# A change to a kernel

A Trainium2 kernel in raw Bass. Each change is traced through the code before it is run; then its result is given, and at the end why.

## The inputs

From the reference program:

~~~python
D_MODEL = 2048
BATCH = 1
SEQ = 256
DEPTH = 1
MEM_LEN = 256
GRID_W = 64
N_MIXERS = 4
GROUP_W = D_MODEL // N_MIXERS
ML_HEADS = 4
ML_DH = GROUP_W // ML_HEADS
ML_CHUNK = 64
ML_CONV = 3
HG_HEADS = 4
HG_DK = GROUP_W // HG_HEADS
HG_CHUNK = 16
FN_GROUPS = 4
FN_CH = GROUP_W // FN_GROUPS
NA_HEADS = 8
NA_DH = GROUP_W // NA_HEADS
NA_KH = 8
NA_KW = 16
XA_HEADS = 4
XA_DH = D_MODEL // XA_HEADS
MOE_GROUPS = 4
MOE_PER_GROUP = 8
MOE_EXPERTS = MOE_GROUPS * MOE_PER_GROUP
MOE_TOPK = 2
MOE_FF = D_MODEL // 4
MOE_BLOCK = 128
EPS = 1e-6
F32 = jnp.float32
IN_SIZES = (GROUP_W, GROUP_W, GROUP_W, GROUP_W, 4 * ML_HEADS,
            GROUP_W, GROUP_W, GROUP_W, GROUP_W, GROUP_W,
            GROUP_W,
            GROUP_W, GROUP_W, GROUP_W)
IN_W = 13 * GROUP_W + 4 * ML_HEADS
kernel_name = 'hybrid_parallel_heads_hmoe_encoder'
_drawn_inputs = setup_inputs
def setup_inputs(seed: int = 0) -> dict:
    key = jax.random.key(seed)
    ks = jax.random.split(key, 24)
    nrm = lambda k, shape, scale: jax.random.normal(k, shape, F32) * scale
    gain = lambda k, shape: 1.0 + 0.02 * jax.random.normal(k, shape, F32)
    gate_base = jnp.tile(jnp.concatenate([jnp.zeros((ML_HEADS,), F32), jnp.linspace(3.0, 6.0, ML_HEADS, dtype=F32)]), 2)
    dsc = D_MODEL ** -0.5
    return {
        'x': nrm(ks[0], (BATCH, SEQ, D_MODEL), 1.0),
        'mem': nrm(ks[1], (BATCH, MEM_LEN, D_MODEL), 1.0),
        'norm_mix': gain(ks[2], (DEPTH, D_MODEL)),
        'norm_cross': gain(ks[3], (DEPTH, D_MODEL)),
        'norm_ffn': gain(ks[4], (DEPTH, D_MODEL)),
        'norm_final': gain(ks[5], (D_MODEL,)),
        'norm_mem': gain(ks[6], (D_MODEL,)),
        'w_in': nrm(ks[7], (DEPTH, D_MODEL, IN_W), dsc),
        'mlstm_conv': nrm(ks[8], (DEPTH, ML_CONV, 2 * GROUP_W), ML_CONV ** -0.5),
        'mlstm_gate_bias': gate_base[None, :] + nrm(ks[9], (DEPTH, 4 * ML_HEADS), 0.1),
        'hgrn_lower_bound': nrm(ks[10], (DEPTH, GROUP_W), 0.1),
        'na_rpb': nrm(ks[11], (DEPTH, NA_HEADS, 2 * NA_KH - 1, 2 * NA_KW - 1), 0.05),
        'group_gain': gain(ks[12], (DEPTH, D_MODEL)),
        'w_out': nrm(ks[13], (DEPTH, D_MODEL, D_MODEL), dsc),
        'xa_wq': nrm(ks[14], (DEPTH, D_MODEL, D_MODEL), dsc),
        'xa_wk': nrm(ks[15], (DEPTH, D_MODEL, D_MODEL), dsc),
        'xa_wv': nrm(ks[16], (DEPTH, D_MODEL, D_MODEL), dsc),
        'xa_wo': nrm(ks[17], (DEPTH, D_MODEL, D_MODEL), dsc),
        'moe_router_group': nrm(ks[18], (DEPTH, D_MODEL, MOE_GROUPS), dsc),
        'moe_router_expert': nrm(ks[19], (DEPTH, D_MODEL, MOE_EXPERTS), dsc),
        'moe_w1': nrm(ks[20], (DEPTH, MOE_EXPERTS, D_MODEL, MOE_FF), dsc),
        'moe_w3': nrm(ks[21], (DEPTH, MOE_EXPERTS, D_MODEL, MOE_FF), dsc),
        'moe_w2': nrm(ks[22], (DEPTH, MOE_EXPERTS, MOE_FF, D_MODEL), MOE_FF ** -0.5),
    }
def setup_inputs(seed=0):
    import zlib
    import numpy as np
    out = dict(_drawn_inputs(seed))
    spreads = {}
    factors = {'norm_cross': 8.0, 'norm_final': 7.543, 'norm_mem': 8.0, 'na_rpb': 2.695, 'norm_ffn': 8.0}
    for name, (base, spread) in spreads.items():
        noise = np.random.default_rng([zlib.crc32(name.encode()), seed]).standard_normal(out[name].shape)
        drawn = base * np.exp(spread * noise) if base else spread * noise
        out[name] = jnp.asarray(drawn.astype(out[name].dtype))
    for name, factor in factors.items():
        out[name] = (out[name] * factor).astype(out[name].dtype)
    return out
~~~

## The kernel

This version passes the check below. Parts that the changes do not touch are left out, as marked.

~~~python
from contextlib import ExitStack
import numpy as np
import concourse.bass as bass
from concourse import mybir
ALU = mybir.AluOpType
ACT = mybir.ActivationFunctionType
AX = mybir.AxisListType
F32 = mybir.dt.float32
I32 = mybir.dt.int32
U32 = mybir.dt.uint32
U8 = mybir.dt.uint8
F32R = mybir.dt.float32r
P = 128
D = 2048
KT = D // P
T = 256
NT = T // P
GW = 512
NH = 4
CH = 4
# ... lines 21 to 23 left out
NE = 32
NG = 4
PG = NE // NG
ECH = 4
UNIT = 2
IN_PARTS = (10, 11)
LAST = ((0, 512), (512, 512), (1024, 512), (1536, 256), (1792, 256))
# ... lines 31 to 33 left out
EPS = 1e-6
GRID_W = 64
NA_H = 8
NA_D = 64
# ... lines 38 to 44 left out
W_IN = [
# ... lines 46 to 57 left out
TURN_BANK = (4, 7, 5, 6)
# ... lines 59 to 81 left out
    before = (c[:, None] < c[None, :]) * 1.0
# ... lines 83 to 118 left out
def load_order():
    order = []
# ... lines 121 to 149 left out
def program(nc, ins, out, dbg=None):
    dbg = dbg or {}
    with ExitStack() as ctx:
# ... lines 153 to 157 left out
        arena = Arena(sb("arena", [P, 202 * 256]))
        extra = Arena(sb("extra", [P, 16 * 256]))
        def at_r(name, kib, shape):
            return nc.alloc_sbuf_tensor_at(name, shape, F32R, offset=base + int(kib * 1024))
# ... lines 162 to 166 left out
        st = sb("stats", [P, 64])
        hmask = sb("hmask", [P, 2 * (HG_LEVELS - 1) * P], U8).rearrange("p (d l t) -> p d l t", d=2, t=P)
        ps = ctx.enter_context(nc.psum_tensor("ps", [P, 8, 512], F32))
# ... lines 170 to 173 left out
        split = {G_IN: (at_r("x_hi", 64, [P, KT, T]), at_r("x_lo", 48, [P, KT, T])),
# ... lines 175 to 177 left out
                 G_XO: (at_r("o_hi", 136, [P, KT, T]), at_r("o_lo", 64, [P, KT, T]))}
        xT = arena(48, KT, T)
        mem = arena(144.25, NT, D)
        y = arena(80, NT, D)
        kT = arena(64, KT, T)
        x0 = arena(112, NT, D)
        x_t, mem_t = arena(80, KT, T), arena(80, KT, T)
        squared = arena(160.25, D)
        v = arena(112, NT, D)
# ... lines 187 to 190 left out
        for n in ("mo", "hq", "hff", "hfb", "hi", "hg", "fu", "nq", "nk", "nv"):
            a_form = n in ("mo", "hi", "hg", "nv")
# ... lines 193 to 223 left out
        htmp = [arena(180.25, NH, T), arena(184.25, NH, T)]
        hone = arena(188.25, T)
        nbias = [arena(189.25, 2, T), arena(191.25, 2, T)]
        ns, npr, npt = arena(148.25, 2, T), arena(150.25, 2, T), arena(152.25, 2, NT, P)
        qT = arena(80, KT, T)
# ... lines 229 to 237 stand in the diff
        sg, hT = arena(201.5, ECH, EB), arena(201, ECH, EB)
        up_ev = arena(52, 2, FF)
        wr = arena(101.5, KT, 36)
        rt = arena(97.5, 1024)
        routec = arena(96, 2 * P + 3 * EB + 2)
        before, ones = routec[:, 0:P], routec[:, P:2 * P]
# ... lines 244 to 259 left out
        assert r_at[0] >= 512
        rank1, weight = small(NE, NT), small(NE, NT)
        count, blocks, blk_in, blk_at, rtmp = [small(NE) for _ in range(5)]
        egrp, gsum, ggate, vdif, w0, w1, negm, over_rank = [small(NT) for _ in range(8)]
# ... lines 264 to 277 stand in the diff
            return unit_of[(n, m, first)] % len(slot_kib) if isinstance(n, int) and n < NE else last_units[(m, first)]
        def piece(n, m, i, many=1):
            kib = slot_kib[slot_of(n, m, i)] + 8 * (i % UNIT)
            home, kib = (arena, kib) if kib < 202 else (extra, kib - 202)
            return home(kib, many * ECH, FF) if m < 2 else home(kib, many, D) if many > 1 else home(kib, D)
        def last_weights(b):
            w = LAST[b][1]
# ... lines 285 to 291 stand in the diff
            if len(shape) == 2:
                return vv.rearrange("p (a b) -> p a b", b=shape[1])
            if len(shape) == 3:
                return vv.rearrange("p (a b c) -> p a b c", b=shape[1], c=shape[2])
            return vv
        S = {}
        for n in ["xt_in0", "xt_in1", "x0_in", "x_in", "mem_in", "mem_t_in", "front_in", "cmix_in", "cdft_in", "cmask_in", "wg_in",
                  "bias_in0", "bias_in1", "wr_in", "fgain_in", "out_done",
# ... lines 300 to 303 left out
                  "ml_w", "ml_sw", "ml_pv", "ml_den", "ml_y", "fn_pe", "fn_act", "fn_dve", "yv_mo", "yv_sq", "yv_dve", "yv_ln", "yv_exp",
                  "hp_act", "hp_dve", "h_sub", "h_exp", "h_mulq", "h_mulk", "h_pe", "h_cp", "h_o", "h_oev",
                  "na_s", "na_m", "na_max", "na_p", "na_r", "na_t", "na_tev", "na_o", "na_y", "y_done",
                  "xs_pe", "xs_max", "xs_p", "xs_diag", "xs_t", "xs_tev", "xs_o", "xs_oa", "xs_od",
# ... lines 308 to 314 stand in the diff
        block = ctx.enter_context(nc.Block())
        w_src = {G_WK: "xa_wk", G_WV: "xa_wv", G_WO: "w_out", G_WQ: "xa_wq", G_XO: "xa_wo"}
        g1, g3, g2 = ins["moe_w1"][0], ins["moe_w3"][0], ins["moe_w2"][0]
        def split_chunk(g, i):
            return g * NCH + i, w_hi[0 if g < G_WO else 1]
        def dense_chunk(g, i):
            if g < G_IN:
                w, c0 = ins["w_in"][0], W_IN[g][2]
            else:
                base = G_IN + 4 * ((g - G_IN) // 4)
                w, c0 = ins[w_src[base]][0], 512 * (g - base)
            return w[i * CH * P:(i + 1) * CH * P, c0:c0 + 512].rearrange("(c p) n -> p c n", p=P)
        def of_expert(w, e):
            return w[e] if isinstance(e, int) else w[bass.ds(e, 1)].rearrange("a k n -> (a k) n")
        def expert_rows(e, m, i, many):
            if m < 2:
                return of_expert((g1, g3)[m], e).rearrange("(p k) n -> p k n", k=KT)[:, ECH * i:ECH * (i + many), :]
            rows_ = of_expert(g2, e).rearrange("(p c) d -> p c d", c=ECH)
            return rows_[:, i:i + many, :] if many > 1 else rows_[:, i, :]
        @block.sync
        def _(sp):
# ... lines 336 to 364 left out
            used = ("up_used0", "up_used1", "dn_used")
            def load_unit(at):
                n, m, i = order[at]
                parts, many = (2, 1) if at in IN_PARTS else (1, UNIT)
                for k in range(parts):
                    if at >= len(slot_kib):
                        was_n, was_m, was_i = order[at - len(slot_kib)]
                        sp.wait_ge(S[used[was_m]], was_n * ECH + was_i + (k + 1 if parts == 2 else UNIT))
                    sp.dma_start(piece(n, m, i + k, many), expert_rows(n, m, i + k, many)).then_inc(s_slot[at % len(slot_kib)], 16)
            def load_over(e, n):
                sp.wait_ge(S["dn_used"], n * ECH - ECH)
                sp.wait_ge(S["last_dn"], len(LAST))
                for m in range(3):
                    for i in range(0, ECH, UNIT):
                        sp.dma_start(piece(n, m, i, UNIT), expert_rows(e, m, i, UNIT)).then_inc(s_slot[slot_of(n, m, i)], 16)
# ... lines 380 to 383 left out
                load_dense(g)
            with nc.allow_non_contiguous_dma(reason="router columns"):
                sp.dma_start(wr[:, :, 0:NG], ins["moe_router_group"][0].rearrange("(c p) n -> p c n", p=P)).then_inc(S["wr_in"], 16)
                sp.dma_start(wr[:, :, NG:], ins["moe_router_expert"][0].rearrange("(c p) n -> p c n", p=P)).then_inc(S["wr_in"], 16)
# ... lines 388 to 404 stand in the diff
                if at >= len(order) - 2:
                    was_n, was_m, was_i = order[at - len(slot_kib)]
                    sp.wait_ge(S[used[was_m]], was_n * ECH + was_i + UNIT)
# ... lines 408 to 414 stand in the diff
                    sp.wait_ge(S["fin_dve"], k * NT + (j + 1))
                    sp.wait_ge(S["fin_act"], k * NT + (j + 1))
                    sp.dma_start(out[0, j * P:(j + 1) * P, :], hg[:, j, :]).then_inc(S["out_done"], 16)
            sp.wait_ge(S["tab_dve"], 1)
# ... lines 419 to 427 left out
        def _(pool):
# ... lines 429 to 440 left out
            def gained(j):
                nc.gpsimd.tensor_tensor(hg[:, j, 0:1024], h[:, j, 0:1024], fgain[:, 0:1024], ALU.mult).then_inc(S["f_gain"], 1)
            pool.wait_ge(S["fgain_in"], 16)
            for j in range(NT):
                pool.wait_ge(S["last_add"], NT + j + 1)
# ... lines 446 to 448 left out
            with pool.Fori(0, OVB) as b:
                with pool.If(b < nov):
                    for q in (0, 2):
                        pool.wait_ge(S["c_add"], b * 4 + (4 * (NE - 1) + q + 1))
                        gained(DONE[q][1])
        @block.tensor
        def _(pe):
            mm = nc.tensor.matmul
            def turn(n, src, part=range(KT // 2)):
                for kk in part:
                    if kk >= 2:
                        pe.wait_ge(S["tp_act" if kk % 2 == 0 else "tp_dve"], kk // 2)
                    o_ = bank(4 + kk % 2, 2, NT, P)
# ... lines 462 to 466 left out
            def turn_split(n, src, part=range(KT // 2)):
                for kk in part:
# ... lines 469 to 472 left out
                    o_ = bank(TURN_BANK[kk % 4], 2, NT, P)
# ... lines 474 to 485 left out
            def dense_split(g, feature_major, act, part=range(NCH)):
                b0 = 2 * (g % 2)
                a_hi, a_lo = act
                for i in part:
# ... lines 490 to 493 left out
                    for c in range(CH):
# ... lines 495 to 498 left out
                        if feature_major:
                            for n in range(4):
                                o_ = ps[:, b0 + n // 2, (n % 2) * T:(n % 2 + 1) * T]
# ... lines 502 to 505 left out
                        else:
                            for j in range(NT):
                                o_, rows_ = ps[:, b0 + j, :], slice(j * P, (j + 1) * P)
# ... lines 509 to 550 left out
            def ml_values(hd):
                for w in range(2):
# ... lines 553 to 556 left out
                    o_ = bank(7 if w == 0 else 5, NT, P + 1)
# ... lines 558 to 619 left out
            for s in range(2 * HG_LEVELS):
# ... lines 621 to 629 left out
                for hd in range(NH):
                    if lev < HG_LEVELS - 2:
                        for u in range(NT):
                            for half in range(2):
                                own = slice(half * 64, half * 64 + 64)
                                t_ = qk[:, hd, u * P + half * 64:u * P + half * 64 + 64]
                                last = mm(bank(b0 + u, NH, P)[own, hd, own], t_, t_, start=True, stop=True)
                    elif lev < HG_LEVELS - 1:
                        for u in range(NT):
                            t_ = qk[:, hd, u * P:(u + 1) * P]
# ... lines 640 to 753 left out
            def last_stream(j, i):
                g, (a_hi, a_lo) = G_XO + 3, split[G_XO]
                n_split, hi_ring = split_chunk(g, i)
                o_, rows_ = ps[:, 2 * (g % 2) + j, :], slice(j * P, (j + 1) * P)
# ... lines 758 to 791 left out
            for n in range(4):
# ... lines 793 to 802 left out
                elif n < 3:
# ... lines 804 to 813 left out
            o_ = bank(7, 3, NE)
            for at, left, j, first, done in ((0, before, 0, True, True), (1, before, 1, True, False), (1, ones, 0, False, True),
                                             (2, ones, 0, True, False), (2, ones, 1, False, True)):
                for own in HALVES:
                    last = mm(o_[own, at, :], left[:, own], hit[:, j, :], start=first, stop=done)
            last.then_inc(S["r_pe"], 1)
            def gather(n):
# ... lines 821 to 823 left out
                elif isinstance(n, int) and n == 1:
                    pe.wait_ge(S["xe_dve"], 1)
                else:
                    pe.wait_ge(S["pick_all"], n - 1 if isinstance(n, int) else n)
# ... lines 828 to 831 left out
            def rank_rows(n):
                if not isinstance(n, int):
                    pe.wait_ge(S["xe_dve"], n + 1)
                elif n + 1 < NE:
                    pe.wait_ge(S["xe_dve"], n + 2)
                else:
                    pe.wait_ge(S["pick_all"], n)
                for j in range(NT):
                    of = rank1[:, n, j:j + 1] if isinstance(n, int) else over_rank[:, j:j + 1]
                    last = mm(ps[:, 5, j * P:(j + 1) * P], of.to_broadcast([P, P]), ident, start=True, stop=True)
# ... lines 842 to 856 stand in the diff
                last.then_inc(S["up_used0" if m == 0 else "up_used1"], 1)
            def sums(n):
                if not (isinstance(n, int) and n == 0):
                    pe.wait_ge(S["e_h"], n)
                for m in range(2):
                    pe.wait_ge(S["ev_g" if m == 0 else "ev_u"], n + 1)
                    for c in range(ECH):
                        for own in HALVES:
                            last = mm(bank(2 + m, ECH, EB)[own, c, :], up_ev[:, m, c * P + own.start:c * P + own.stop], stack,
                                      start=True, stop=True)
                    last.then_inc(S["sum_g" if m == 0 else "sum_u"], 1)
            def down(n, i):
                if i == 0:
                    pe.wait_ge(S["e_h"], n + 1)
# ... lines 871 to 877 stand in the diff
                last.then_inc(S["dn_used"], 1)
            def comb(n, q, b0=6, behind=0, at=None):
                u, j = (q // 2, q % 2) if at is None else at
                if q == 0:
                    pe.wait_ge(S["pick_all"], n + 1)
                    pe.wait_ge(S["ev_lo"], n + 1 if isinstance(n, int) else n)
                if not isinstance(n, int):
                    pe.wait_ge(S["c_add"], n * 4 + (q - behind - 4))
                elif 4 * n + q > behind:
                    pe.wait_ge(S["c_add"], n * 4 + (q - behind))
                for part in (d_hi, d_lo):
                    for b in range(2):
                        rows_ = slice(EB * (2 * u + b), EB * (2 * u + b + 1))
                        last = mm(ps[:, b0 + b, :], pick[rows_, j * P:(j + 1) * P], part[rows_, :],
                                  start=(part is d_hi), stop=(part is d_lo))
                last.then_inc(S["c_pe"], 1)
            def products(n):
                sums(n)
                rank_rows(n)
                for i in range(ECH):
                    down(n, i)
            def block_n(n, back, par, then=True, counts=False):
# ... lines 900 to 906 left out
                for i in range(ECH):
# ... lines 908 to 910 left out
                for i in range(ECH):
# ... lines 912 to 915 left out
                products(n)
                for q in range(4):
                    comb(n, q, 6 - 6 * (q % 2), 1, DONE[q])
            gather(0)
            block_n(0, None, 0)
# ... lines 921 to 935 stand in the diff
                last.then_inc(S["last_dn"], 1)
# ... lines 937 to 951 stand in the diff
            for b in range(1, len(LAST)):
                last_products(b)
                for j in range(NT):
                    last_comb(b - 1, j)
            for j in range(NT):
                last_comb(len(LAST) - 1, j)
            pe.wait_ge(S["tab_dve"], 1)
            nov = pe.value_load(table[0:1, 96:97], min_val=0, max_val=OVB)
            with pe.Fori(0, OVB) as b:
                with pe.If(b < nov):
                    pe.wait_ge(S["c_add"], b * 4 + (4 * NE - 4))
                    pe.wait_ge(S["last_add"], NT * len(LAST))
# ... lines 964 to 967 left out
        def _(act):
            fn = nc.scalar.activation
            steps, calls = [0], [0]
            def step(ins_):
                steps[0] += 1
                ins_.then_inc(S["act_step"], 1)
                act.wait_ge(S["act_step"], steps[0])
            def sqrt_table():
                fn(st[:, 60:61], ident[:, 0:1], ACT.Sqrt)
            def exp_table():
                fn(st[:, 60:61], ident[:, 0:1], ACT.Exp)
            def squares(src, to):
                sqrt_table()
                step(fn(to, src[:, 0, :], ACT.Square, accum_out=st[:, 0:1]))
                fn(to, src[:, 1, :], ACT.Square, accum_out=st[:, 1:2]).then_inc(S["sq_act"], 1)
            def rsqrt(w):
                calls[0] += 1
                act.wait_ge(S["var_dve"], calls[0])
                fn(st[:, 16:16 + w], st[:, 8:8 + w], ACT.Sqrt).then_inc(S["rs_act"], 1)
            def turned(n, dst, gain, part=range(KT // 2)):
                for kk in part[::2]:
                    act.wait_ge(S["tp_pe"], n * (KT // 2) + kk + 1)
                    for u in range(2):
                        k = 2 * kk + u
                        last = fn(dst[:, k, :], ps[:, 4 + kk % 2, u * T:(u + 1) * T], ACT.Copy, scale=cols[:, gain * KT + k:gain * KT + k + 1])
                    last.then_inc(S["tp_act"], 1)
            def turned_hi(n, dst, gain, part=range(KT // 2)):
                for kk in part:
                    act.wait_ge(S["ts_pe"], n * (KT // 2) + kk + 1)
                    for u in range(2):
                        k = 2 * kk + u
                        last = fn(dst[:, k, :], ps[:, TURN_BANK[kk % 4], u * T:(u + 1) * T], ACT.Copy, scale=cols[:, gain * KT + k:gain * KT + k + 1])
# ... lines 1000 to 1005 left out
            def high(g, part):
                for i in part:
# ... lines 1008 to 1011 left out
                    for u in range(2):
                        fn(hi_ring[(2 * n + u) % 4][:], ring_a[i][:, 2 * u:2 * u + 2, :], ACT.Copy).then_inc(S["w_hi"], 1)
            def dense_out(g, dst, scale=1.0):
# ... lines 1015 to 1017 left out
                fn(dst, ps[:, 2 * (g % 2), :] if len(dst.shape) == 2 else bank(2 * (g % 2), NH, P), ACT.Copy, scale=scale).then_inc(S["proj_a"], 1)
# ... lines 1019 to 1069 left out
            def memory_hi(part):
                for n in part:
                    act.wait_ge(S["m_gain"], n + 1)
                    fn(split["mem"][0][:, CH * n:CH * (n + 1), :], mem_t[:, CH * n:CH * (n + 1), :], ACT.Copy).then_inc(S["m_hi"], 1)
            gates_f = [flat(buf[name]) for name in ("hff", "hfb")]
            for g in range(G_IN + 1):
# ... lines 1076 to 1100 left out
                if g == G_IN - 1:
                    memory_hi((2, 3))
                    act.wait_ge(S["fn_pe"], 1)
                    fn(fa[:, 0].rearrange("p g c n -> p (g c n)"), flat(ps[:, 4:6, :]), ACT.Copy).then_inc(S["fn_act"], 1)
                    high(g, (2,))
                    act.wait_ge(S["yv_mo"], 1)
                    for j in range(NT):
                        fn(ysq[:, j, :], yml[:, j, :], ACT.Square, accum_out=st[:, j:j + 1]).then_inc(S["yv_sq"], 1)
# ... lines 1109 to 1119 left out
                    fn(yfn[:, 0, :], ps[:, 6, :], ACT.Copy).then_inc(S["fn_act"], 1)
# ... lines 1121 to 1123 left out
                    for j in range(NT):
                        fn(ysq[:, j, :], yfn[:, j, :], ACT.Square, accum_out=st[:, 2 + j:3 + j]).then_inc(S["yv_sq"], 1)
# ... lines 1126 to 1147 left out
            fn(y[:, 0, GW:2 * GW], ps[:, 4, :], ACT.Copy).then_inc(S["h_oev"], 1)
            for m in range(NA_H // 2 * NT):
# ... lines 1150 to 1155 left out
                for u in range(2):
                    fn(npr[:, u, :], ns[:, u, :], ACT.Exp, bias=st[:, 52 + u:53 + u], accum_out=st[:, 54 + u:55 + u]).then_inc(S["na_p"], 1)
# ... lines 1158 to 1162 left out
                fn(npt.rearrange("p u s t -> p (u s t)"), ps[:, 5, :], ACT.Copy).then_inc(S["na_tev"], 1)
# ... lines 1164 to 1194 left out
            def xa_exp(hd):
# ... lines 1196 to 1198 left out
                for j in range(NT):
                    fn(xp[hd][:, j, :], bank(4 + hd, NT, T)[:, j, :], ACT.Exp, bias=st[:, 52 + j:53 + j], scale=st[:, 62 + j:63 + j],
                       accum_out=st[:, 54 + j:55 + j]).then_inc(S["xs_p"], 1)
            def xa_turned(hd):
                act.wait_ge(S["xs_t"], hd + 1)
                fn(flat(xpt[hd]), ps[:, 4 + hd, :], ACT.Copy).then_inc(S["xs_tev"], 1)
            def xa_out_hi(hd):
                b0 = 2 - 2 * (hd % 2)
                act.wait_ge(S["xs_o"], hd + 1)
                fn(split[G_XO][0][:, 4 * hd:4 * hd + 4, :].rearrange("p c t -> p (c t)"), flat(ps[:, b0:b0 + 2, :]), ACT.Copy).then_inc(S["xs_oa"], 1)
# ... lines 1209 to 1228 left out
            def part_square(n, j):
                fn(arena(200, 512), h[:, j, GW * n:GW * (n + 1)], ACT.Square, accum_out=st[:, 44 + 4 * j + n:45 + 4 * j + n]).then_inc(S["sq_part"], 1)
# ... lines 1231 to 1250 left out
            def root_of(j):
                calls[0] += 1
                act.wait_ge(S["var_dve"], calls[0])
                fn(st[:, 16 + j:17 + j], st[:, 8 + j:9 + j], ACT.Sqrt).then_inc(S["rs_act"], 1)
            def normalised(j):
                act.wait_ge(S["rms_dve"], 2 + j)
                fn(hn[:, j, :], h[:, j, :], ACT.Copy, scale=st[:, 40 + j:41 + j]).then_inc(S["hn_act"], 1)
# ... lines 1258 to 1272 left out
            for j in range(NT):
                step(fn(gexp, logit[:, j, 0:NG], ACT.Exp, bias=negm[:, j:j + 1], scale=st[:, 40 + j:41 + j], accum_out=gsum[:, j:j + 1]))
            act.wait_ge(S["r_dve"], 3)
            fn(vdif, vdif, ACT.Exp).then_inc(S["r_act"], 1)
            def up_out(n, m):
                act.wait_ge(S["up_used0" if m == 0 else "up_used1"], n * ECH + ECH)
                if not (isinstance(n, int) and n == 0):
                    act.wait_ge(S["sum_g" if m == 0 else "sum_u"], n)
                fn(up_ev[:, m, :].rearrange("p (c q) -> p c q", c=ECH), ps[:, m, :].rearrange("p (q c) -> p c q", c=ECH), ACT.Copy).then_inc(S["ev_g" if m == 0 else "ev_u"], 1)
            def silu(n):
# ... lines 1283 to 1285 left out
                fn(flat(sg), flat(bank(2, ECH, EB)), ACT.Silu).then_inc(S["e_sg"], 1)
            def down_out():
                fn(d_hi[:], ps[:, 4, :], ACT.Copy).then_inc(S["ev_d"], 1)
            def block_n(n, back):
                if back is not None:
                    silu(back)
                if back is not None:
                    act.wait_ge(S["dn_used"], back * ECH + ECH)
                    if not (isinstance(back, int) and back == 0):
                        act.wait_ge(S["c_pe"], back * 4)
# ... lines 1296 to 1298 left out
            def root(j, k):
                act.wait_ge(S["f_var"], k * NT + (j + 1))
                fn(st[:, 16 + j:17 + j], st[:, 8 + j:9 + j], ACT.Sqrt).then_inc(S["f_root"], 1)
            def scaled(j, k):
                act.wait_ge(S["f_inv"], k * NT + (j + 1))
                act.wait_ge(S["f_gain"], k * NT + (j + 1))
                fn(hg[:, j, 0:1024], hg[:, j, 0:1024], ACT.Copy, scale=st[:, 24 + j:25 + j]).then_inc(S["fin_act"], 1)
# ... lines 1306 to 1333 stand in the diff
                sqrt_table()
                act.wait_ge(S["dn_used"], n * ECH)
                act.wait_ge(S["c_pe"], n * 4 - 4)
                act.wait_ge(S["last_pe"], NT * len(LAST))
                down_out()
                def square(q):
                    u, j = DONE[q]
                    act.wait_ge(S["c_add"], n * 4 + (q - 3))
                    if q == 0:
                        act.wait_ge(S["f_root"], k * NT)
                    else:
                        act.wait_ge(S["f_sq"], k * 4 + (q - 4))
                    fn(sq_out, h[:, j, 1024 * u:1024 * (u + 1)], ACT.Square, accum_out=st[:, 44 + q:45 + q]).then_inc(S["f_sq"], 1)
                square(0)
                square(1)
                root(0, k)
# ... lines 1350 to 1352 left out
                root(1, k)
# ... lines 1354 to 1364 left out
            with act.Fori(0, OVB) as b:
                with act.If(b < nov):
# ... lines 1367 to 1370 left out
                    fn(st[:, 60:61], ident[:, 0:1], ACT.Copy)
        @block.vector
        def _(dve):
            V = nc.vector
            steps, calls, norms = [0], [0], [0]
            def step(ins_):
                steps[0] += 1
                ins_.then_inc(S["dve_step"], 1)
                dve.wait_ge(S["dve_step"], steps[0])
            def rsqrt(w, inv):
                calls[0] += 1
                ss, var, root, r, t_ = st[:, 0:w], st[:, 8:8 + w], st[:, 16:16 + w], st[:, 24:24 + w], st[:, 32:32 + w]
                V.tensor_scalar(var, ss, inv, EPS, ALU.mult, ALU.add).then_inc(S["var_dve"], 1)
# ... lines 1384 to 1414 left out
            def low(g, part):
                for i in part:
                    n, hi_ring = split_chunk(g, i)
                    for u in range(2):
                        dve.wait_ge(S["w_hi"], 2 * n + u + 1)
                        V.tensor_tensor(w_lo[i][:, 2 * u:2 * u + 2, :], ring_a[i][:, 2 * u:2 * u + 2, :],
                                        hi_ring[(2 * n + u) % 4][:].bitcast(F32), ALU.subtract).then_inc(S["w_lo"], 1)
# ... lines 1422 to 1447 left out
            def beside(g):
# ... lines 1449 to 1454 left out
                if g in (1, 2):
# ... lines 1456 to 1461 left out
                    for c in range(NH):
                        o_, i_ = buf[dst][:, c, 1:T], buf[raw][:, c, 0:T - 1]
                        last = V.scalar_tensor_tensor(o_, i_, tap(0, c), o_, ALU.mult, ALU.add)
                    step(last)
                    for c in range(NH):
                        o_, i_ = buf[dst][:, c, 0:T - 1], buf[raw][:, c, 1:T]
# ... lines 1468 to 1529 left out
            def log_decay(w):
# ... lines 1531 to 1533 left out
                V.tensor_tensor(flat(htmp[w]), flat(he[w]), f, ALU.subtract).then_inc(S["hp_dve"], 1)
            def memory_rows(part):
                for n in part:
                    at = mem_t[:, CH * n:CH * (n + 1), :]
                    V.tensor_tensor(at, at, bc_mid(mem_rms, CH), ALU.mult).then_inc(S["m_rows"], 1)
            def memory_gains(part):
                for n in part:
                    at = mem_t[:, CH * n:CH * (n + 1), :]
                    dve.wait_ge(S["m_rows"], n + 1)
                    V.tensor_tensor(at, at, bc_last(cols[:, 3 * KT + CH * n:3 * KT + CH * (n + 1)], T), ALU.mult).then_inc(S["m_gain"], 1)
            def memory_lo(part):
                hi, lo = split["mem"]
                for n in part:
                    ks = slice(CH * n, CH * (n + 1))
                    dve.wait_ge(S["m_hi"], n + 1)
                    V.scalar_tensor_tensor(lo[:, ks, :], mem_t[:, ks, :], 1.0, hi[:, ks, :].bitcast(F32), ALU.mult, ALU.subtract).then_inc(S["m_lo"], 1)
            for g in range(G_IN + 1):
# ... lines 1551 to 1584 left out
                if g == G_IN - 1:
# ... lines 1586 to 1597 left out
                    V.tensor_scalar(st[:, 8:12], st[:, 0:4], 1.0 / GW, EPS, ALU.mult, ALU.add).then_inc(S["yv_dve"], 1)
# ... lines 1599 to 1606 left out
            for w in range(2):
                for c in range(NH):
                    o_, i_ = hb[w][:, c, :], he[w][:, c, :]
                    if w == 1:
                        o_, i_ = o_[:, ::-1], i_[:, ::-1]
# ... lines 1612 to 1620 left out
            def decay(s):
# ... lines 1622 to 1627 left out
                if w == 0:
                    V.tensor_tensor(e0_, mid, b0_, ALU.subtract)
                    V.tensor_tensor(e1_, b1_, mid, ALU.subtract).then_inc(S["h_sub"], 1)
                else:
                    V.tensor_tensor(e0_, b0_, mid, ALU.subtract)
                    V.tensor_tensor(e1_, mid, b1_, ALU.subtract).then_inc(S["h_sub"], 1)
# ... lines 1634 to 1641 left out
            def scores(s):
# ... lines 1643 to 1646 left out
                if lev == HG_LEVELS - 1:
                    o_ = decay_to[:, w, :, P:2 * P] if w == 0 else decay_to[:, w, :, 0:P]
                    V.tensor_copy(o_, bank(b0, NH, P)).then_inc(S["h_cp"], 1)
# ... lines 1650 to 1656 left out
            def first_norms():
                var, r, t_ = st[:, 8:12], st[:, 24:28], st[:, 32:36]
# ... lines 1659 to 1689 left out
            def newton(w):
                calls[0] += 1
                dve.wait_ge(S["rs_act"], calls[0])
                var, root, r, t_ = st[:, 8:8 + w], st[:, 16:16 + w], st[:, 24:24 + w], st[:, 32:32 + w]
# ... lines 1694 to 1697 left out
            def head_squares():
# ... lines 1699 to 1702 left out
                V.tensor_scalar(st[:, 8:8 + NT * NH], st[:, 0:NT * NH], 1.0 / P, EPS, ALU.mult, ALU.add).then_inc(S["var_dve"], 1)
# ... lines 1704 to 1710 left out
                step(V.tensor_tensor(yh, yh, buf["hg"], ALU.mult))
            def group_squares(m):
# ... lines 1713 to 1716 left out
                V.tensor_scalar(st[:, 8:8 + NT], st[:, 0:NT], 1.0 / GW, EPS, ALU.mult, ALU.add).then_inc(S["var_dve"], 1)
# ... lines 1718 to 1723 left out
            for m in range(NA_H // 2 * NT):
# ... lines 1725 to 1744 left out
                V.reciprocal(st[:, 44:46], st[:, 54:56]).then_inc(S["na_r"], 1)
# ... lines 1746 to 1748 left out
                for u in range(2):
                    c0 = 3 * GW + (2 * i + u) * NA_D
                    V.tensor_scalar(y[:, j, c0:c0 + NA_D], bank(6, 2, NA_D)[:, u, :], st[:, 44 + u:45 + u], None, ALU.mult).then_inc(S["na_y"], 1)
# ... lines 1752 to 1796 left out
            def xa_out_lo(hd):
# ... lines 1798 to 1800 left out
                V.tensor_tensor(heads(split[G_XO][1]), flat(ps[:, b0:b0 + 2, :]), heads(split[G_XO][0]).bitcast(F32),
                                ALU.subtract).then_inc(S["xs_od"], 1)
# ... lines 1803 to 1826 left out
            def last_add(j):
# ... lines 1828 to 1836 left out
            def variance_of(j):
                dve.wait_ge(S["sq_part"], 7 + j)
                step(V.tensor_reduce(st[:, j:j + 1], st[:, 44 + 4 * j:48 + 4 * j], AX.X, ALU.add))
                V.tensor_scalar(st[:, 8 + j:9 + j], st[:, j:j + 1], 1.0 / D, EPS, ALU.mult, ALU.add).then_inc(S["var_dve"], 1)
            def inverse_of(j):
                calls[0] += 1
                var, root, r, t_ = (st[:, c + j:c + j + 1] for c in (8, 16, 24, 32))
# ... lines 1844 to 1847 left out
                V.scalar_tensor_tensor(st[:, 40 + j:41 + j], t_, 1.5, r, ALU.add, ALU.mult).then_inc(S["rms_dve"], 1)
# ... lines 1849 to 1895 left out
            def tokens(n, par):
                dve.wait_ge(S["g_pe"], n + 1)
                if not isinstance(n, int):
                    dve.wait_ge(S["up_used1"], n * ECH - ECH)
                elif n >= 2:
                    dve.wait_ge(S["up_used1"], (n - 1) * ECH)
# ... lines 1902 to 1931 left out
            step(V.tensor_reduce(eid, rtmp, AX.X, ALU.add))
            step(V.tensor_scalar(eid, eid, float(NE - 1), None, ALU.min))
            step(V.tensor_tensor(blk_at, blk_in, blocks, ALU.subtract))
            step(V.tensor_scalar(rtmp, iota[:, 0:NE], eid, None, ALU.is_equal))
            step(V.tensor_tensor(rtmp, rtmp, blk_at, ALU.mult))
            step(V.tensor_reduce(first, rtmp, AX.X, ALU.add))
            step(V.tensor_tensor(first, iotap, first, ALU.subtract))
            step(V.tensor_scalar(first, first, float(EB), float(EB), ALU.mult, ALU.add))
            for k, col_ in enumerate((eid, first)):
                last = V.tensor_scalar(ov_rhs[:, k, :], ident[:, 0:OVB], col_, None, ALU.mult)
            last.then_inc(S["r_dve"], 1)
            def gating(n, past=False):
                dve.wait_ge(S["e_sg"], n + 1)
                dve.wait_ge(S["sum_u"], n + 1)
                if past:
                    dve.wait_ge(S["last_dn"], len(LAST))
                if not (isinstance(n, int) and n == 0):
                    dve.wait_ge(S["dn_used"], n * ECH - ECH if past else n * ECH)
                V.tensor_tensor(flat(hT), flat(bank(3, ECH, EB)), flat(sg), ALU.mult).then_inc(S["e_h"], 1)
            def picked(n, past=False):
                dve.wait_ge(S["row_pe"], n + 1)
                if not (isinstance(n, int) and n == 0):
                    dve.wait_ge(S["c_add"], n * 4 - 4 if past else n * 4)
                V.tensor_scalar(pick[:], ps[:, 5, 0:T], row1, None, ALU.is_equal).then_inc(S["pick_all"], 1)
            def down_lo(n, past=False):
                dve.wait_ge(S["ev_d"], n if past else n + 1)
                if not (isinstance(n, int) and n == 0):
                    dve.wait_ge(S["c_pe"], n * 4 - 4 if past else n * 4)
                V.tensor_tensor(d_lo[:], ps[:, 4, :], d_hi[:].bitcast(F32), ALU.subtract).then_inc(S["ev_lo"], 1)
            def add(n, e, q, b0=6, at=None):
                u, j = (q // 2, q % 2) if at is None else at
                hv = h[:, j, 1024 * u:1024 * (u + 1)]
                dve.wait_ge(S["c_pe"], n * 4 + (q + 1 if at is None else q - 3))
                V.scalar_tensor_tensor(hv, flat(ps[:, b0:b0 + 2, :]), weight_of(e, j), hv, ALU.mult, ALU.add).then_inc(S["c_add"], 1)
# ... lines 1966 to 1975 left out
            def inverse(j, k, step_f):
                var, root, r, t_ = (st[:, c + j:c + j + 1] for c in (8, 16, 24, 32))
                dve.wait_ge(S["f_root"], k * NT + (j + 1))
                step_f(V.reciprocal(r, root))
                step_f(V.tensor_tensor(t_, r, r, ALU.mult))
                step_f(V.scalar_tensor_tensor(t_, t_, -0.5, var, ALU.mult, ALU.mult))
# ... lines 1982 to 2013 stand in the diff
                picked(n, True)
                dve.wait_ge(S["last_pe"], NT * len(LAST))
                down_lo(n, True)
                def variance(j):
                    dve.wait_ge(S["f_sq"], k * 4 + (2 * j - 2))
                    step_f(V.tensor_tensor(st[:, j:j + 1], st[:, 44 + 2 * j:45 + 2 * j], st[:, 45 + 2 * j:46 + 2 * j], ALU.add))
                    V.tensor_scalar(st[:, 8 + j:9 + j], st[:, j:j + 1], 1.0 / D, EPS, ALU.mult, ALU.add).then_inc(S["f_var"], 1)
                n_step = [0]
                def step_f(ins_):
                    n_step[0] += 1
                    ins_.then_inc(S["f_step"], 1)
                    dve.wait_ge(S["f_step"], k * (2 * 4) + (n_step[0] - 8))
# ... lines 2026 to 2029 left out
                inverse(0, k, step_f)
                variance(1)
                inverse(1, k, step_f)
# ... lines 2033 to 2047 left out
            with dve.Fori(0, OVB) as b:
                with dve.If(b < nov):
                    n = b + NE
                    e = dve.value_load(table[0:1, bass.ds(b + 32, 1)], min_val=0, max_val=NE - 1)
                    V.tensor_scalar(over_rank, ranks_of(e), over_first[:, bass.ds(b, 1)], None, ALU.subtract).then_inc(S["over_dve"], 1)
# ... lines 2053 to 2078 left out
~~~

## The check

Each version is built for the chip and then run in the instruction-level simulator with its race detector on. The run must end, and the outputs must be finite and agree with the reference within bounds. A version can fail by a data race, a semaphore race, a deadlock, NaN or inf, wrong values, a read of memory that it has not written, or a refusal by the build. The simulator fills memory that was never written with NaN and refuses most reads of bytes that still belong to an earlier tile.

## Change 1, to the kernel above

~~~diff
--- before.py
+++ after.py
@@ -229,9 +229,9 @@
         xp = [arena(128 + 2 * i, NT, T) for i in range(XA_H)]
         xpt = [arena(192 + 2 * i, NT, T) for i in range(XA_H)]
         d_hi, d_lo, pick = at_r("d_hi", 101.5, [P, 512]), at_r("d_lo", 97.5, [P, 512]), at_r("pick", 200, [P, T])
-        fgain, sq_out = arena(56, D), arena(152, 1024)
+        fgain, sq_out = arena(56, D), extra(0, 1024)
         hn = arena(64, NT, D)
-        hg = arena(120, NT, D)
+        hg = arena(80, NT, D)
         DONE = ((0, 0), (1, 0), (0, 1), (1, 1))
         sel = arena(103.5, NT, EB)
         xe = [arena(48, KT, EB), arena(50, KT, EB)]
@@ -264,14 +264,21 @@
         goh4 = small(NT, 4)
         eid, first, gexp = small(1), small(1), small(4)
         ov_rhs, over_first = small(2, OVB), small(OVB)
-        slot_kib = [kib + 8 * k for kib in (202, 104, 120, 152, 184, 80, 16, 32, 136, 168) for k in range(0, 2, UNIT)]
+        slot_kib = [kib + 8 * k for kib in (104, 120, 202, 80, 136, 152, 168, 184, 16, 32) for k in range(0, 2, UNIT)]
         order = load_order()
         unit_of = {unit: at for at, unit in enumerate(order)}
         loads = [0] * len(slot_kib)
         landed = []
+        def whole(at):
+            first = at % len(slot_kib)
+            return at % 2 == 0 and 2 * len(slot_kib) <= at < len(order) - 6 and slot_kib[first + 1] == slot_kib[first] + 16
         for at in range(len(order)):
-            loads[at % len(slot_kib)] += 2 if at in IN_PARTS else 0 if at >= len(order) - 2 else 1
-            landed.append(loads[at % len(slot_kib)])
+            k = at % len(slot_kib)
+            if whole(at - at % 2):
+                k -= at % 2
+            if not (at % 2 and whole(at - 1)):
+                loads[k] += 2 if at in IN_PARTS else 0 if at >= len(order) - 2 else 1
+            landed.append((k, loads[k]))
         last_units = {unit[1:]: unit_of[unit] % len(slot_kib) for unit in order if unit[0] == NE - 1}
         def slot_of(n, m, i):
             first = i - i % UNIT
@@ -285,7 +292,8 @@
             kib = slot_kib[(len(order) - 2 + (b > 1)) % len(slot_kib)] + (0, 8, 0, 8, 12)[b]
             home, kib = (arena, kib) if kib < 202 else (extra, kib - 202)
             return home(kib, ECH, w)
-        last_hi, last_lo = [d_hi, at_r("last_hi", 156, [P, 512])], [d_lo, at_r("last_lo", 158, [P, 512])]
+        last_d = [arena(136 + 2 * b, LAST[b][1]) for b in range(len(LAST))]
+        last_pick, LAST_BANK, PARTS = pick[:].bitcast(F32), (4, 5, 2, 3, 4), (2, len(LAST))
         def bank(b, *shape):
             w = int(np.prod(shape))
             vv = ps[:, b, 0:w]
@@ -308,7 +316,7 @@
                   "sq_part", "rms_dve", "hn_act", "sel_dve", "over_dve",
                   "xo_half", "r_pe", "r_dve", "r_act", "g_pe", "xt_dve", "row_pe", "tab_dve",
                   "xe_dve", "up_used0", "up_used1", "dn_used", "ev_g", "ev_u", "sum_g", "sum_u", "e_sg", "e_h",
-                  "ev_d", "ev_lo", "last_lo", "pick_all", "c_pe", "c_add", "last_in0", "last_in1", "last_in2", "last_in3", "last_in4", "last_dn", "last_d", "last_pe", "last_add", "last_sq", "f_step", "f_sq", "f_var", "f_root", "f_inv", "f_gain", "fin_dve", "fin_act"]:
+                  "ev_d", "ev_lo", "pick_all", "c_pe", "c_add", "last_in0", "last_in1", "last_in2", "last_in3", "last_in4", "last_dn", "last_d", "last_pe", "last_add", "last_sq", "f_step", "f_sq", "f_var", "f_root", "f_inv", "f_gain", "fin_dve", "fin_act"]:
             S[n] = sem(n)
         s_ring = [sem(f"ring_a{i}") for i in range(RING_A)]
         s_slot = [sem(f"slot{k}") for k in range(len(slot_kib))]
@@ -388,17 +396,18 @@
             sp.dma_start(routec, ins["c_route"]).then_inc(S["wr_in"], 16)
             for g in range(G_WQ + 1, G_XO + 2):
                 load_dense(g)
-            load_unit(0)
+            load_unit(2)
             sp.wait_ge(S["xs_o"], XA_H)
             for m in range(2):
                 load_dense(G_XO + 2 + m)
-                for at in (2 * m + 1, 2 * m + 2):
+                for at in ((0, 1), (3, 5, 7))[m]:
                     load_unit(at)
-            load_unit(5)
             sp.wait_ge(S["chunk_used"], (G_XO + 3) * NCH + 2)
-            load_unit(6)
+            load_unit(8)
             sp.wait_ge(S["chunk_used"], (G_XO + 4) * NCH)
-            for at in range(7, len(order)):
+            for at in (4, 6, 9):
+                load_unit(at)
+            for at in range(len(slot_kib), len(order)):
                 if order[at] == (3, 0, 0):
                     sp.wait_ge(S["r_pe"], 1)
                     sp.dma_start(fgain, ins["norm_final"].rearrange("(a d) -> a d", a=1).to_broadcast([P, D])).then_inc(S["fgain_in"], 16)
@@ -408,7 +417,12 @@
                     for b in (0, 1) if at == len(order) - 2 else (2, 3, 4):
                         c0, w = LAST[b]
                         sp.dma_start(last_weights(b), of_expert(g2, NE - 1).rearrange("(p c) d -> p c d", c=ECH)[:, :, c0:c0 + w]).then_inc(S[f"last_in{b}"], 16)
-                else:
+                elif whole(at):
+                    was_n, was_m, was_i = order[at + 1 - len(slot_kib)]
+                    sp.wait_ge(S[used[was_m]], was_n * ECH + was_i + UNIT)
+                    n, m, _ = order[at]
+                    sp.dma_start(piece(n, m, 0, ECH), expert_rows(n, m, 0, ECH)).then_inc(s_slot[at % len(slot_kib)], 16)
+                elif not (at % 2 and whole(at - 1)):
                     load_unit(at)
             def store(k):
                 for j in range(NT):
@@ -842,15 +856,16 @@
                 last.then_inc(S["row_pe"], 1)
             def arrived(n, m, i):
                 if isinstance(n, int) and n < NE:
-                    return 16 * landed[unit_of[(n, m, i - i % UNIT)]]
-                return (n + (1 - NE + loads[slot_of(n, m, i)])) * 16
+                    k, times = landed[unit_of[(n, m, i - i % UNIT)]]
+                    return s_slot[k], 16 * times
+                return s_slot[slot_of(n, m, i)], (n + (1 - NE + loads[slot_of(n, m, i)])) * 16
             def up(n, m, i, par):
                 if i == 0:
                     if m == 0:
                         pe.wait_ge(S["xe_dve"], n + 1)
                     if not (isinstance(n, int) and n == 0):
                         pe.wait_ge(S["ev_g" if m == 0 else "ev_u"], n)
-                pe.wait_ge(s_slot[slot_of(n, m, i)], arrived(n, m, i))
+                pe.wait_ge(*arrived(n, m, i))
                 for c in range(ECH):
                     last = mm(ps[EB * c:EB * (c + 1), m, :], xe[par][:, ECH * i + c, :], piece(n, m, i)[:, c, :],
                               start=(i == 0), stop=(i == ECH - 1))
@@ -871,7 +886,7 @@
                     if not (isinstance(n, int) and n == 0):
                         pe.wait_ge(S["ev_d"], n if isinstance(n, int) else n - 1)
                         pe.wait_ge(S["ev_lo"], n if isinstance(n, int) else n - 1)
-                pe.wait_ge(s_slot[slot_of(n, 2, i)], arrived(n, 2, i))
+                pe.wait_ge(*arrived(n, 2, i))
                 for b in range(4):
                     last = mm(ps[EB * b:EB * (b + 1), 4, :], hT[:, i, :], piece(n, 2, i)[:, b * 512:(b + 1) * 512],
                               start=(i == 0), stop=(i == ECH - 1))
@@ -921,15 +936,15 @@
             for n in range(1, NE):
                 block_n(n, n - 1, n % 2, then=(n < NE - 1), counts=(n == 1))
             def last_products(b):
-                bank_, w = 4 + b % 2, LAST[b][1]
+                bank_, w = LAST_BANK[b], LAST[b][1]
                 if b == 0:
                     pe.wait_ge(S["e_h"], NE)
                     pe.wait_ge(S["ev_d"], NE - 1)
                     pe.wait_ge(S["ev_lo"], NE - 1)
                 elif b == 1:
                     pe.wait_ge(S["pick_all"], NE)
-                else:
-                    pe.wait_ge(S["last_lo"], b - 1)
+                elif b == 4:
+                    pe.wait_ge(S["last_d"], 1)
                 pe.wait_ge(S[f"last_in{b}"], 16)
                 for i in range(ECH):
                     last = mm(ps[EB * i:EB * (i + 1), bank_, 0:w], hT[:, i, :], last_weights(b)[:, i, :], start=True, stop=True)
@@ -937,15 +952,14 @@
             def last_comb(b, j):
                 w = LAST[b][1]
                 if j == 0:
-                    pe.wait_ge(S["last_lo"], b + 1)
+                    pe.wait_ge(S["last_d"], b + 1)
                 if b == 0:
                     pe.wait_ge(S["pick_all"], NE)
                     pe.wait_ge(S["c_add"], 4 * NE - 4)
                 elif b >= 2:
                     pe.wait_ge(S["last_add"], NT * (b - 2) + j + 1)
-                o_, left = ps[:, 6 - 6 * (b % 2) + j, 0:w], pick[:, j * P:(j + 1) * P]
-                mm(o_, left, last_hi[b % 2][:, 0:w], start=True, stop=False)
-                mm(o_, left, last_lo[b % 2][:, 0:w], start=False, stop=True).then_inc(S["last_pe"], 1)
+                o_, left = ps[:, 6 - 6 * (b % 2) + j, 0:w], last_pick[:, j * P:(j + 1) * P]
+                mm(o_, left, last_d[b], start=True, stop=True).then_inc(S["last_pe"], 1)
             sums(NE - 1)
             rank_rows(NE - 1)
             last_products(0)
@@ -1306,28 +1320,26 @@
             def last_out(b):
                 w = LAST[b][1]
                 act.wait_ge(S["last_dn"], b + 1)
-                if b == 0:
-                    act.wait_ge(S["c_pe"], 4 * NE - 4)
-                elif b >= 2:
-                    act.wait_ge(S["last_pe"], NT * (b - 1))
-                fn(last_hi[b % 2][:, 0:w], ps[:, 4 + b % 2, 0:w], ACT.Copy).then_inc(S["last_d"], 1)
-            def last_squares(b):
-                c0, w = LAST[b]
-                for j in range(NT):
-                    act.wait_ge(S["last_add"], NT * b + j + 1)
-                    if NT * b + j:
-                        act.wait_ge(S["last_sq"], NT * b + j)
-                    fn(sq_out[:, 0:w], h[:, j, c0:c0 + w], ACT.Square, accum_out=st[:, 44 + 5 * j + b:45 + 5 * j + b]).then_inc(S["last_sq"], 1)
+                fn(last_d[b], ps[:, LAST_BANK[b], 0:w], ACT.Copy).then_inc(S["last_d"], 1)
+            def last_square(u, j):
+                act.wait_ge(S["last_add"], NT * (PARTS[u] - 1) + j + 1)
+                if NT * u + j:
+                    act.wait_ge(S["last_sq"], NT * u + j)
+                fn(sq_out, h[:, j, 1024 * u:1024 * (u + 1)], ACT.Square, accum_out=st[:, 44 + 2 * j + u:45 + 2 * j + u]).then_inc(S["last_sq"], 1)
             def last_n():
                 silu(NE - 1)
                 sqrt_table()
-                last_out(0)
-                for b in range(1, len(LAST)):
+                for b in range(4):
                     last_out(b)
-                    last_squares(b - 1)
-                last_squares(len(LAST) - 1)
+                last_square(0, 0)
+                last_out(4)
+                last_square(0, 1)
+                last_square(1, 0)
+                last_square(1, 1)
+                act.wait_ge(S["f_var"], NT)
+                fn(st[:, 16:18], st[:, 8:10], ACT.Sqrt).then_inc(S["f_root"], 2)
+                act.wait_ge(S["f_inv"], NT)
                 for j in range(NT):
-                    root(j, 0)
                     scaled(j, 0)
             def finish_n(n, k):
                 silu(n)
@@ -1982,32 +1994,27 @@
                 V.scalar_tensor_tensor(r, t_, 1.5, r, ALU.add, ALU.mult).then_inc(S["f_inv"], 1)
                 dve.wait_ge(S["f_inv"], k * NT + (j + 1))
                 V.scalar_tensor_tensor(hg[:, j, 1024:], h[:, j, 1024:], r, fgain[:, 1024:], ALU.mult, ALU.mult).then_inc(S["fin_dve"], 1)
-            def low_part(b):
-                w = LAST[b][1]
-                dve.wait_ge(S["last_d"], b + 1)
-                if b == 0:
-                    dve.wait_ge(S["c_pe"], 4 * NE - 4)
-                elif b >= 2:
-                    dve.wait_ge(S["last_pe"], NT * (b - 1))
-                V.tensor_tensor(last_lo[b % 2][:, 0:w], ps[:, 4 + b % 2, 0:w], last_hi[b % 2][:, 0:w].bitcast(F32), ALU.subtract).then_inc(S["last_lo"], 1)
             def last_n():
                 gating(NE - 1)
                 picked(NE - 1)
-                low_part(0)
                 for b, (c0, w) in enumerate(LAST):
-                    if b + 1 < len(LAST):
-                        low_part(b + 1)
                     for j in range(NT):
                         hv = h[:, j, c0:c0 + w]
                         dve.wait_ge(S["last_pe"], NT * b + j + 1)
                         V.scalar_tensor_tensor(hv, ps[:, 6 - 6 * (b % 2) + j, 0:w], weight_of(NE - 1, j), hv, ALU.mult, ALU.add).then_inc(S["last_add"], 1)
+                var, root, r, t_ = (st[:, c:c + NT] for c in (8, 16, 24, 32))
+                dve.wait_ge(S["last_sq"], 2 * NT)
+                step(V.tensor_reduce(st[:, 0:NT], st[:, 44:44 + 2 * NT].rearrange("p (j u) -> p j u", u=2), AX.X, ALU.add))
+                V.tensor_scalar(var, st[:, 0:NT], 1.0 / D, EPS, ALU.mult, ALU.add).then_inc(S["f_var"], 2)
+                dve.wait_ge(S["f_root"], NT)
+                step(V.reciprocal(r, root))
+                step(V.tensor_tensor(t_, r, r, ALU.mult))
+                step(V.scalar_tensor_tensor(t_, t_, -0.5, var, ALU.mult, ALU.mult))
+                V.scalar_tensor_tensor(r, t_, 1.5, r, ALU.add, ALU.mult).then_inc(S["f_inv"], 2)
+                dve.wait_ge(S["f_inv"], NT)
+                dve.wait_ge(S["fgain_in"], 16)
                 for j in range(NT):
-                    dve.wait_ge(S["last_sq"], NT * (len(LAST) - 1) + j + 1)
-                    step(V.tensor_reduce(st[:, j:j + 1], st[:, 44 + 5 * j:49 + 5 * j], AX.X, ALU.add))
-                    V.tensor_scalar(st[:, 8 + j:9 + j], st[:, j:j + 1], 1.0 / D, EPS, ALU.mult, ALU.add).then_inc(S["f_var"], 1)
-                    if j == 0:
-                        dve.wait_ge(S["fgain_in"], 16)
-                    inverse(j, 0, step)
+                    V.scalar_tensor_tensor(hg[:, j, 1024:], h[:, j, 1024:], st[:, 24 + j:25 + j], fgain[:, 1024:], ALU.mult, ALU.mult).then_inc(S["fin_dve"], 1)
             def finish_n(n, e, k):
                 gating(n, True)
                 dve.wait_ge(S["last_add"], NT * len(LAST))
~~~

### Trace

1. Hunks in the diff's order.
- Buffers: `sq_out` moves from arena 152 to `extra(0, 1024)`, `hg` from arena 120 to 80.
- `slot_kib` is permuted; new `whole(at)`; `landed` holds (slot, count) pairs.
- `last_d` (five pieces from arena 136) replaces `last_hi`/`last_lo`; new `last_pick`, `LAST_BANK`, `PARTS`.
- Semaphore `last_lo` removed.
- SP: first loads reordered; pairs loaded by one DMA.
- PE: `arrived` returns (semaphore, value); `last_products` uses banks 4,5,2,3,4; `last_comb` is one fp32 matmul.
- ACT: `last_out`, `last_square`, `last_n` rewritten, one Sqrt for both rows.
- DVE: `low_part` removed, the final norm done for both rows, increments of 2.

2. Slot addresses. The old set is {202,104,120,152,184,80,16,32,136,168}; the new tuple has the same ten values, 16 KiB each. Is anything newly overlapped? `routec` starts at 96 and slot 80 ends there; `sel` at 103.5 takes 256 B and ends before 104; slot 184 ends at 200, where `pick` begins. The map is unchanged and no space grows.

3. First loads. Old: 202 before `xs_o`; 104,120 after dense G_XO+2; 152,184,80 after G_XO+3; 16 after the first `chunk_used` wait; 32,136,168 after the second. New: unit 2=202; 0,1=104,120; 3,5,7=80,152,184; 8=16; 4,6,9=136,168,32. Each address keeps its gate. All ten units are issued before the loop starts at 10, so none is missed or repeated.

4. `whole`. There are NE × 3 × 2 = 192 units, so whole needs even `at` with 20 <= at < 186. Pairs by slot: (104,120) yes, (202,80) no, (136,152), (168,184), (16,32) yes. At 20: one DMA of `piece(n, m, 0, ECH)`; m<2 gives 16 rows of 512 fp32 = 32 KiB, m=2 gives 4×2048 fp32 = 32 KiB: two adjacent slots. `expert_rows(..., 0, ECH)` gives matching shapes. PE's `piece(n,m,2)` reads slot+1, 16 KiB on, where the second half landed.
This needs each even unit and its successor to be halves 0 and 2 of one matrix. `load_order` is left out, so that pairing is not settled by a printed line.

5. Slot reuse. SP waits for `order[at + 1 - 10]`, value `was_n*4+was_i+2`. Given the pairing, that is the later half of the old matrix, and the counter rises in PE program order; the Trainium skill states that matmuls complete in program order. Both halves are free then. At 184 the wait is on unit 175, at 180 on 171. Could it wait on something PE reaches only after `at`? With expert order, at=20 waits for expert 1's down (units 10,11), which follows at most expert 2's ups, units 12..15, already issued. No cycle appears.

6. Counts. Slot 0: unit 0 gives 1, unit 10 adds 2 (IN_PARTS), so 3; unit 20 whole gives 4, with unit 21 recorded as (0, 4). Slot 1: unit 1 gives 1, unit 11 gives 3, then none. Slot 7: units 7 and 17, then 187 separately gives 3. The SP branches use the same predicate as the counting loop, including `not (at % 2 and whole(at - 1))`. Units 190,191 add none and signal `last_in`. Overflow n=32 waits for (1+loads)*16 on the slot that `load_over` increments. Each refill of a slot by a unit of `order` follows a `used` wait, which follows PE's wait on the earlier unit's value, so those fills of two units do not mix on one semaphore.

7. Tail buffers. The last weights use slots 0 and 1 (104, 120), 16 KiB each: +0,+8 and +0,+8,+12 with widths 512,512 and 512,256,256. They fit. In expert order expert 31 holds slots 6..9,0,1, leaving 2,3,4,5: `sq_out` is slot 2, `hg` slot 3, `last_d` 136..146 inside slot 4. Could `load_over` overwrite `last_d` while ACT or PE still uses it? It waits only for `last_dn`, so safety depends on slot 4 not being in `last_units`. The bound `len(order) - 6` fits expert 31 being the last six, but the order lines are unseen. No fault is shown.
The earlier readers of slots 2..4 are matmuls before `last_dn`; ACT writes after `last_dn`, Pool writes `hg` after `last_add` 3. Closed for the normal path.

8. PSUM. b=0 in bank 4 waits `ev_d`, `ev_lo` 31. b=1 in bank 5 waits `pick_all` 32, after DVE's read. b=2,3 in banks 2,3: is SiLU or gating still reading? `e_h >= 32` at b=0 follows gating, which reads bank 3 and itself waits `e_sg`, after ACT's read of bank 2. b=4 in bank 4 waits `last_d` 1, after ACT's read of b=0. Combine banks are 6,7 then 0,1; 0,1 were evacuated before `sums` passed `ev_g`, `ev_u` 32; reuse waits `last_add`. For overflow, PE waits `last_add` 10, which implies all five `last_d` reads. No collision.

9. Operands. `pick` holds 0/1 in F32R and is bitcast to F32; `last_d` is F32, so both sides agree. `rank_rows` already runs a 128-column fp32 matmul into PSUM. One fp32 product replaces the high/low pair; the rows hold the same partial sums by quadrant. DVE still writes `pick` through `picked(31)`, and PE waits `pick_all` 32.

10. Tail order. PE: products 0, products 1, comb 0, products 2, comb 1, products 3, comb 2, products 4, comb 3, comb 4. ACT: outs 0..3, `last_square(0,0)` waiting `last_add` 2*1+0+1 = 3, then out 4. Does PE need out 4 sooner? Add 3 is (b=1, j=0), needing comb 1 and `last_d` 2 only. Comb 4 needs `last_d` 5, after ACT passes. The chain ends.

11. Squares. u=0 waits 3 and 4: columns 0..1023 are LAST 0,1. u=1 waits 9 and 10: columns 1024..2047 from 2,3,4. `last_sq` waits are none,1,2,3, total 4 = 2*NT, matching DVE. Accumulators land at 44+2j+u and the view `(j u)` sums u into row j. Correct.

12. Norm. `f_var` rises by 2, ACT waits 2 and roots columns 8:10; `f_root` +2, `f_inv` +2. Totals equal the old two single increments, so overflow's `k*NT` thresholds hold. Is an increment of 2 legal? The Trainium skill gives increments of 1 for compute semaphores without describing a refusal of 2; some doubt remains. The dependent DVE steps are separated by `step`, `f_root` and `f_inv`. `scaled(j,0)` waits `f_gain`, so Pool's first half is written before ACT scales it; DVE writes the other half after `fgain_in`. Store still gets NT each of `fin_dve`, `fin_act`.
For overflow, ACT's `f_var` wait follows the DVE reduction of columns 44..47, so later squares cannot overwrite them early.

13. Weighing: no certain fault is found. The riskiest new access is the 32 KiB paired load, closed by `order[at + 1 - len(slot_kib)]` if the hidden order keeps halves adjacent. Next are the `last_d` slot in overflow and the +2 increments. The forecast is that the version passes.

Verdict before the run: it passes the check (chance of passing: 82 in 100).

### Result

The version passed the check. It also gave the right result on a Trainium2 chip.

## Why change 1 passed

A near version read memory that it had not written, or went out of bounds:

~~~text
RuntimeError: Attempt to read data for sbuf tensor arena (id: 6) accessed memory that's potentially conflicting with
  - pick_73 (line 161, 
~~~

From that version to this one:

~~~diff
--- before.py
+++ after.py
@@ -294,5 +294,5 @@
             return home(kib, ECH, w)
         last_d = [arena(136 + 2 * b, LAST[b][1]) for b in range(len(LAST))]
-        last_pick, LAST_BANK, PARTS = arena(200, T), (4, 5, 2, 3, 4), (2, len(LAST))
+        last_pick, LAST_BANK, PARTS = pick[:].bitcast(F32), (4, 5, 2, 3, 4), (2, len(LAST))
         def bank(b, *shape):
             w = int(np.prod(shape))
~~~

The easiest place to break was the new fp32 left operand of `last_comb`. `picked(NE - 1)` writes its bytes through `pick`, a separate F32R tensor from `at_r("pick", 200, [P, T])`. `last_pick = pick[:].bitcast(F32)` changes only the dtype: the read stays on the tensor that was written, and `pe.wait_ge(S["pick_all"], NE)` orders it after the write.

The near version differs only in `arena(200, T)`. That view appears to cover the same bytes (the line that sets `base` is left out), but it belongs to tensor `arena`. The simulator refused it: reading "sbuf tensor arena" was "potentially conflicting with" `pick_73`. The message is cut short and names no instruction; the reader is likely the `last_comb` matmul. The deciding rule comes from the message: most reads are refused where their bytes belong to another overlapping tensor, even at the intended address. No chip run of the near version is shown.

The other new buffers keep one name: `last_d` is written by ACT and read by PE through `arena`. The merged loads hold because `landed` gives both halves the single slot semaphore that the DMA raises, and SP waits for the old unit at `order[at + 1 - len(slot_kib)]`.

The trace in hindsight. The forecast was right. Step 9 met the deciding operand but closed it as a dtype match; it named `pick` as the tensor that DVE writes, but did not ask whether the read has to go through that same tensor, which is what the near version got wrong.

Step 7 is false twice. "It waits only for `last_dn`": `load_over` also waits for `dn_used` at `n * ECH - ECH`, which is 124 for n = 32. "`last_d` 136..146": the last piece is 256 wide, 1 KiB from 144, so the end is 145.

Steps 4, 5 and 7 rested on the left-out `load_order`. The pass supports the halves being adjacent. It also settles step 12's doubt about increments of 2, and so does the chip run. Whether the overflow path ran is not shown.

To carry over. When a change gives a buffer a second dtype view where separately allocated tensors overlap, check that each read goes through the tensor that was written, as `pick[:].bitcast(F32)` does, and not through another tensor at the same address.
